# A change to a kernel

A Trainium2 kernel in Tile. Each change is traced through the code before it is run; then its result is given, and at the end why.

## The inputs

From the reference program:

~~~python
D_MODEL = 1024
BATCH = 1
SEQ = 512
DEPTH = 1
HEAD_DIM = 64
MEM_LEN = 256
NORM_EPS = 1e-6
NEG = -1e30
SCALE = HEAD_DIM ** -0.5
A_HEADS = 4
A_CONFIGS = ((128, 1), (512, 4), (2048, 16))
B_HEADS = 4
SB_BLOCK = 128
C_HEADS = 4
C_KV_HEADS = 2
C_WINDOW = 128
D_HEADS = 4
MOBA_BLOCK = 256
MOBA_TOPK = 3
MOBA_QCHUNK = 16
BAND_BLOCK = 128
REL_BUCKETS = 32
REL_MAX_DIST = 2048
A_BIAS_LO = 0
C_BIAS_LO = A_HEADS
D_BIAS_LO = A_HEADS + C_HEADS
REL_HEADS = A_HEADS + C_HEADS + D_HEADS
X_HEADS = 4
X_HEAD_DIM = 64
X_W = X_HEADS * X_HEAD_DIM
X_SCALE = X_HEAD_DIM ** -0.5
D_FF = 4 * D_MODEL
A_W = A_HEADS * HEAD_DIM
B_W = B_HEADS * HEAD_DIM
C_QW = C_HEADS * HEAD_DIM
C_KVW = C_KV_HEADS * HEAD_DIM
D_W = D_HEADS * HEAD_DIM
IN_WIDTH = 3 * A_W + 3 * B_W + C_QW + 2 * C_KVW + 3 * D_W
MIX_WIDTH = A_W + B_W + C_QW + D_W
DEPTH_2 = 2
CTX_LEN = 256
GRID_W = 64
A_WIDTH = 512
A_GROUPS = 4
CHUNK = 128
B_HEADS_2 = 8
B_QK_DIM = 64
B_V_DIM = 2 * B_QK_DIM
Q_BLOCK = 128
CONV_W = 3
def setup_inputs(seed=0):
    out = dict(first_inputs(seed))
    for name, value in second_inputs(seed + 1).items():
        if name != "x":
            out[name + "_2"] = value
    return out
def setup_inputs(seed=0):
    import zlib
    import numpy as np
    out = dict(_drawn_inputs(seed))
    spreads = {}
    factors = {'g_group': 3.155,
     'sinks': 8.0,
     'g_cross': 8.0,
     'g_mem': 8.0,
     'g_mlp': 3.232,
     'norm1_g_2': 4.537,
     'norm2_g_2': 19.636,
     'sgu_ln_g_2': 52.279,
     'sgu_b_2': 52.221,
     'q_norm_g_2': 31.46,
     'k_norm_g_2': 33.232,
     'lam_q1_2': 3.578,
     'lam_k1_2': 200.0,
     'lam_q2_2': 6.678,
     'lam_k2_2': 200.0,
     'subln_g_2': 200.0,
     'ffn_conv_b_2': 19.925}
    for name, (base, spread) in spreads.items():
        noise = np.random.default_rng([zlib.crc32(name.encode()), seed]).standard_normal(out[name].shape)
        drawn = base * np.exp(spread * noise) if base else spread * noise
        out[name] = __import__('jax').numpy.asarray(drawn.astype(out[name].dtype))
    for name, factor in factors.items():
        out[name] = (out[name] * factor).astype(out[name].dtype)
    return out
~~~

## The kernel

This version passes the check below. Parts that the changes do not touch are left out, as marked.

~~~python
import copy
import heapq
import math
from contextlib import ExitStack
import numpy as np
import concourse.bass as bass
import concourse.tile as tile
from concourse import mybir
F32 = mybir.dt.float32
F32R = mybir.dt.float32r
AF = mybir.ActivationFunctionType
ALU = mybir.AluOpType
AX = mybir.AxisListType
PSUM = bass.MemoryType.PSUM
DRAM = bass.MemoryType.DRAM
P = 128
D = 1024
KT = 8
S = 512
CT = 256
# ... lines 21 to 35 left out
        self.k, self.T, self.nt, self.which, self.wh = kern, T, T // P, which, None
class Kern:
    def __init__(self, tc, I, out, ctx):
        self.tc, self.nc, self.I, self.out, self.ctx = tc, tc.nc, I, out, ctx
# ... lines 40 to 42 left out
        self.chain, self.last_pe, self.spent = False, None, 0.0
        self.pe_log = []
    def nm(self, s):
        self.uid += 1
        return f"{s}_{self.uid}"
# ... lines 48 to 59 left out
    def load(self, dst, src, ahead=None):
# ... lines 61 to 69 left out
    def mm(self, out, lhsT, rhs, **k):
        self.spent += math.prod(out.shape[1:]) * self.c_mm * (1 if rhs.dtype == F32R else 4)
        return self.pe(self.nc.tensor.matmul(out, lhsT, rhs, **k))
    def tr(self, out, *a, **k):
        self.spent += math.prod(out.shape[1:]) * self.c_mm * 2
        return self.pe(self.nc.tensor.transpose(out, *a, **k))
    def after(self, delay, fn, res=(), need=()):
        flag = []
        self.seq += 1
        heapq.heappush(self.pend, (self.clock + delay, self.seq, fn, res, need, flag))
        return flag
# ... lines 81 to 97 left out
    def run(self, streams, share=None, chain=False, tune=None):
        self.clock, self.pend, self.chain, self.last_pe = 0.0, [], chain, None
# ... lines 100 to 104 left out
        done, wait, spent = [False] * n, [None] * n, [0.0] * n
# ... lines 106 to 124 left out
    def wchunk(self, st, src):
        nc = self.nc
        if len(src.shape) == 3:
            src = src.rearrange("p a b -> p (a b)")
        elif len(src.shape) == 4:
            src = src.rearrange("p a b c -> p (a b c)")
        total, F = src.shape[1], st.wF
        pieces = []
# ... lines 133 to 144 left out
    def proj_t(self, ps, W, X, off=0):
        mm = self.mm
# ... lines 147 to 152 left out
    def proj_ts(self, ps, W, X, off=0):
        mm = self.mm
# ... lines 155 to 162 left out
    def proj_x(self, ps, W, X, i, N):
        mm = self.mm
        sl = slice(i * P, (i + 1) * P)
# ... lines 166 to 175 left out
    def rstd_b(self, st, xs, width, mid=None):
        nc = self.nc
        T, nt, lt = st.T, st.nt, self.lat_us
# ... lines 179 to 208 left out
    def norm_hl(self, st, xs, width, gain, shift=None, mid=None):
        nc = self.nc
        lt = self.lat_us
        rb = yield from self.rstd_b(st, xs, width, mid)
        H = []
        for j, x in enumerate(xs):
# ... lines 215 to 221 left out
            else:
                nc.scalar.activation(hl[:, 0, :], t, AF.Identity, bias=shift(j), scale=1.0)
                nc.vector.scalar_tensor_tensor(hl[:, 1, :], t, shift(j), hl[:, 0, :].bitcast(F32),
                                               ALU.add, ALU.subtract)
            H.append(hl)
        yield self.pause(lt["nh"] * len(xs) * T_S(st))
        return H
    def square(self, st, sums, k, x, sl, j, scale=1.0):
# ... lines 230 to 232 left out
        for o in range(sl.start, sl.stop, w):
            q = acc[:, o:o + w] if j == 0 else st.th()
            nc.scalar.activation(q, x[:, o:o + w], AF.Square, scale=scale)
# ... lines 236 to 239 left out
    def norm_half(self, st, hf, sums, xs, H, gain, shift, r1=None):
        nc, lt = self.nc, self.lat_us
        w, nt = st.T // 2, st.nt // 2
        sl = slice(hf * w, hf * w + w)
        yield self.pause(lt["sq"] - 1.5)
        yield self.when(st.r_tp)
        ps = st.ps_tp()
        for k, (acc, *last) in enumerate(sums):
            for i in range(nt):
                c, o = 2 * (k * nt + i), i * P
                self.mm(ps[:, c:c + 2], acc[:, sl.start + o:sl.start + o + P], self.ones[:, :2], start=True, stop=False)
                self.mm(ps[:, c:c + 2], last[hf][:, o:o + P], self.ones[:, :2], start=False, stop=True)
        self.hold(st.r_tp, lt["tp"])
        two = len(sums) == 2
# ... lines 254 to 262 left out
        yield self.pause(lt["pow"])
        yield self.when(st.r_tp)
        pb = st.ps_tp()
        for i in range(nr):
            o = (i + nt) % nr if two else i
            self.mm(pb[:, i * P:(i + 1) * P], rs[:, o:o + 1].to_broadcast([P, P]), self.ident, start=True, stop=True)
        self.hold(st.r_tp, lt["nb"])
        for j, x in enumerate(xs):
            t = st.th()
            nc.vector.scalar_tensor_tensor(t, x[:, sl], gain(j), pb[:, :w], ALU.mult, ALU.mult)
            nc.scalar.activation(H[j][:, 0, sl], t, AF.Identity, bias=shift(j), scale=1.0)
            if j % 2:
                nc.scalar.activation(t, t, AF.Identity, bias=shift(j), scale=1.0)
                nc.gpsimd.tensor_tensor(H[j][:, 1, sl], t, H[j][:, 0, sl].bitcast(F32), op=ALU.subtract)
            else:
                nc.vector.scalar_tensor_tensor(H[j][:, 1, sl], t, shift(j), H[j][:, 0, sl].bitcast(F32),
                                               ALU.add, ALU.subtract)
            if two and j == 3:
                t = st.th()
                nc.scalar.activation(t, pb[:, w:2 * w], AF.Copy)
                nc.scalar.dma_start(r1[:, sl], t)
        yield
    def tail(self, st, X, weights, A, update, norm):
        T, w = st.T, st.T // 2
        for n in range(KT - st.keep):
            ps = st.ps_mm()
            self.proj_t(ps, weights(n), A)
            update(n, ps, slice(0, T))
            self.square(st, norm["sums"], 0, X[n], slice(0, T), n)
            yield
        Ws = [weights(n) for n in range(KT - st.keep, KT)]
        for hf in range(2):
            sl = slice(hf * w, hf * w + w)
            for n, W in zip(range(KT - st.keep, KT), Ws):
                ps = st.ps_mm()[:, :w]
                self.proj_t(ps, W, [a[:, :, sl] for a in A])
                update(n, ps, sl)
                self.square(st, norm["sums"], 0, X[n], sl, n)
                yield
            yield from self.norm_half(st, hf, xs=X, **norm)
    def consts(self):
        nc, I = self.nc, self.I
        cp = self.cpool = self.pool(self.ctx, "const")
        def load(name, shape, key=None, src=None):
            t = cp.tile(shape, F32, tag=name, name=name)
            self.load(t, I[key or name] if src is None else src)
# ... lines 309 to 316 stand in the diff
        nc.vector.memset(self.mhalf, -0.5)
        with self.tc.high_priority():
            self.gv1 = load("gv1", [P, 6, KT])
    def make_bias(self, st, ap):
        nc, I = self.nc, self.I
        rel = self.cload("rel", [32, 12])
        w = 640
        self.vec_d = self.dpool.tile([12, w], F32, tag="vec_d", name="vec_d")
        for a, b in ((0, 512), (512, w)):
# ... lines 326 to 329 left out
            ps = st.ps_mm()
# ... lines 331 to 339 left out
    def bias_turn(self, st, ap, r, width):
        t = ap.tile([P, 512], F32, tag="bias", bufs=2, name=self.nm("bias"))
        ps = st.ps_mm()
        self.mm(ps[:, :width], self.anti, r[:, :width], start=True, stop=True)
        self.nc.scalar.activation(t[:, :width], ps[:, :width], AF.Copy, scale=8.0)
        return t
    def block1_proj(self, st, es):
        nc, I = self.nc, self.I
        bp = self.b4pool
        lt = self.lat_us
# ... lines 350 to 353 left out
        with ExitStack() as e2:
# ... lines 355 to 358 left out
            for j in range(KT):
                x = xp.tile([P, S], F32, tag="x", bufs=8, name=self.nm("x"))
                hl = st.hl()
                with self.tc.high_priority():
                    self.load(x, I["xT"][:, j, :])
                    g = self.gv1[:, 0, j:j + 1]
                    nc.scalar.activation(hl[:, 0, :], x, AF.Copy, scale=g)
                    nc.vector.scalar_tensor_tensor(hl[:, 1, :], x, g, hl[:, 0, :].bitcast(F32), ALU.mult, ALU.subtract)
# ... lines 367 to 377 left out
        def stat():
            for i in range(4):
                for k, a in enumerate((acc, q)):
# ... lines 381 to 384 left out
            self.after(lt["pow"], spread, [(st.r_tp, lt["tp"] + 1.0)])
        def spread():
            pb = st.ps_tp()
            for i in range(4):
                self.mm(pb[:, i * P:(i + 1) * P], rs[:, i:i + 1].to_broadcast([P, P]), self.ident, start=True, stop=True)
            nc.scalar.activation(rb, pb, AF.Copy)
            spread_done.append(1)
        spread_done = []
        self.after(4.0, stat)
        yield
        def proj_pair(ci, scale=1.0):
            t = bp.tile([P, 2, 512], F32, tag="b4", bufs=6, name=self.nm("qk"))
            out = []
            for a in range(2):
                W = early.pop(ci + a, None) or self.wchunk(st, I["w1t"][ci + a])
                ps = st.ps_mm()
# ... lines 401 to 418 left out
        R = self.R = {}
# ... lines 420 to 427 left out
        tp = st.ps_tp()
# ... lines 429 to 441 left out
    def block1_attn(self, st, ap):
        nc, I = self.nc, self.I
        R, lt = self.R, self.lat_us
# ... lines 445 to 448 left out
        pair = {}
        def when(r):
            return lambda: r[0] <= self.clock
        def hold(r, us):
            r[0] = self.clock + us
            r.sort()
# ... lines 455 to 505 left out
        def softmax_head(m, t, q, k, v, off, T, width, sink=None):
# ... lines 507 to 509 left out
            pr = pair.setdefault((m, t), {})
            for i in range(4):
                lo = 0 if sink is None else max(i - 1, 0) * P
# ... lines 513 to 548 left out
        def stick_head(t, q, k, v, off):
# ... lines 550 to 552 left out
            pr = pair.setdefault((1, t), {})
# ... lines 554 to 638 left out
        qh = [(cq[:, h % 2, :], 64 * (h // 2)) for h in range(4)]
# ... lines 640 to 642 left out
    def block1_cross(self, st, ap):
        nc, I, lt = self.nc, self.I, self.lat_us
# ... lines 645 to 653 left out
        X = []
# ... lines 655 to 690 left out
        for hp in range(2):
            yt = st.ps_av()
            for h in (2 * hp, 2 * hp + 1):
                o = 64 * (h % 2)
                for i in range(4):
# ... lines 696 to 704 left out
                    nc.scalar.activation(s[:, :CT], ps[:, :CT], AF.Exp, bias=nm[:, 0:1], scale=1.0,
                                         accum_out=nm[:, 1:2])
# ... lines 707 to 721 left out
        self.X = X
    def block1_mlp(self, st):
        nc, I = self.nc, self.I
        L = self.lay[0]
        gg = self.small()
        g = lambda m: (lambda j: self.gv1[:, m, j:j + 1])
        X = self.X
        H = yield from self.norm_hl(st, X, D, g(4))
        yield
        lo = 0
# ... lines 732 to 758 left out
        st.X = X
        st.H = [st.hl() for _ in range(KT)]
# ... lines 761 to 764 left out
        nc, I = self.nc, self.I
# ... lines 766 to 792 left out
        nc.scalar.activation(th, cflat, AF.Tanh, scale=0.5)
# ... lines 794 to 798 left out
    def ada_tiles(self, l):
        cp, I, L = self.cpool, self.I, self.lay[l]
# ... lines 801 to 805 left out
    def ada(self, st, l, ap, n0=0, n1=24):
        nc, I = self.nc, self.I
        cp = self.cpool
# ... lines 809 to 811 left out
        L = self.lay[l]
        mod, adab, gn = L["mod"], L["adab"], L["gn"]
        for n in range(n0, n1):
# ... lines 815 to 823 left out
            row = ap.tile([P, 256], F32, tag="row", bufs=1, name=self.nm("row"))
            nc.scalar.activation(row, ps, AF.Copy)
            self.hold(st.r_mm, 1.0)
            yield
            yield self.pause(1.0)
            yield self.when(st.r_tp)
# ... lines 830 to 832 left out
            self.hold(st.r_tp, 0.8)
            nc.vector.tensor_tensor(mod[:, 2 * n:2 * n + 2, :], pm[:, :4].rearrange("p (b c) -> p b c", c=2),
                                    adab[:, 2 * n:2 * n + 2].unsqueeze(2).to_broadcast([P, 2, 2]), ALU.add)
            if n in (7, 19):
                key, gi, m = ("G1", 0, 1) if n == 7 else ("G2", 1, 4)
                nc.vector.scalar_tensor_tensor(L[key], mod[:, 8 * m:8 * m + 8, :], 1.0,
                                               gn[:, gi, :].unsqueeze(2).to_broadcast([P, KT, 2]), ALU.add, ALU.mult)
# ... lines 840 to 844 left out
    def layer_params(self, l):
        nc, I = self.nc, self.I
        cp = self.cpool
        L = self.lay[l]
        def bc(key, width, tag):
            t = cp.tile([P, width], F32, tag=tag, bufs=1, name=self.nm(tag))
            self.load(t, I[key][l:l + 1, :].to_broadcast([P, width]))
# ... lines 852 to 854 left out
        pr = self.mpool.tile([P, 2, 64], F32, tag="lampr", name=self.nm("lampr"))
        nc.vector.tensor_tensor(pr, lv[:, 0:2, :], lv[:, 2:4, :], ALU.mult)
        nc.vector.tensor_reduce(dd[:, 0:2], pr, AX.X, ALU.add)
        nc.scalar.activation(dd[:, 2:4], dd[:, 0:2], AF.Exp)
        nl = L["nlam"] = cp.tile([P, 1], F32, tag=f"nlam{l}", name=f"nlam{l}")
        nc.vector.tensor_tensor(nl, dd[:, 2:3], dd[:, 3:4], ALU.subtract)
# ... lines 861 to 868 left out
        lk = L["lnk"] = cp.tile([P, 1], F32, tag=f"lnk{l}", name=f"lnk{l}")
# ... lines 870 to 873 left out
        for nme, sc in (("q", 0.125), ("k", 1.0)):
            gt = bc(nme + "g", 64, f"{nme}g{l}")
            if sc != 1.0:
                nc.vector.tensor_scalar(gt, gt, sc, None, op0=ALU.mult)
# ... lines 878 to 881 left out
        L["cw"] = self.cload(f"cw{l}", [P, 4, 3], src=I["convw"][l])
        L["fcw"] = self.cload(f"fcw{l}", [P, 44, 3], src=I["ffncw"][l])
        L["fcb"] = self.cload(f"fcb{l}", [P, 44], src=I["ffncb"][l])
    def rope_params(self, l, ap):
        nc, I = self.nc, self.I
        L = self.lay[l]
        C = ap.tile([P, 4, 4, 64], F32, tag="rc", name=self.nm("rc"))
        Sn = ap.tile([P, 4, 4, 64], F32, tag="rs", name=self.nm("rs"))
        raw = [ap.tile([P, 4, 64], F32, tag="tk", bufs=4, name=self.nm("rr")) for _ in range(2)]
# ... lines 891 to 893 left out
        for g in range(4):
            gt = L["kg" if g < 2 else "qg"]
            nc.vector.tensor_tensor(C[:, :, g, :], raw[0], gt[:, None, :].to_broadcast([P, 4, 64]), ALU.mult)
            gw = gt.rearrange("p (a h f) -> p a h f", a=2, h=2)
            for hf in range(2):
                nc.vector.tensor_tensor(half(Sn[:, :, g, :])[:, :, :, hf, :], half(raw[1])[:, :, :, hf, :],
                                        gw[:, None, :, 1 - hf, :].to_broadcast([P, 4, 2, 16]), ALU.mult)
        L["rc"], L["rs"] = C, Sn
    def qk_tok(self, st, l, src, i, ap, gains=None):
        nc = self.nc
        L = self.lay[l]
        v4 = lambda t: t.rearrange("p (j d) -> p j d", j=4)
        tk = lambda nme: ap.tile([P, 256], F32, tag="tk", bufs=st.tkb, name=self.nm(nme))
        sq = tk("sq")
        nc.scalar.activation(sq, src, AF.Square)
        ss = self.small()
# ... lines 910 to 916 stand in the diff
            t2 = tk("t2")
            nc.vector.tensor_tensor(t1, src, L["rc"][:, i, :, :].rearrange("p g d -> p (g d)"), ALU.mult)
            a5 = lambda t: t.rearrange("p (j h f) -> p j h f", h=2, f=16)
            sn = L["rs"][:, i, :, :].rearrange("p g d -> p (g d)")
            for hf in range(2):
                nc.vector.tensor_tensor(a5(t2)[:, :, hf, :], a5(src)[:, :, 1 - hf, :], a5(sn)[:, :, hf, :], ALU.mult)
            nc.vector.tensor_tensor(t1, t1, t2, ALU.add)
        nc.vector.tensor_tensor(v4(t1), v4(t1), ss[:, 8:12].unsqueeze(2).to_broadcast([P, 4, 64]), ALU.mult)
        return t1
    def pause(self, us):
        t = self.clock + self.spent + us
        return lambda: self.clock >= t
    def when(self, r):
        return lambda: r[0] <= self.clock
    def hold(self, r, us):
        r[0] = self.clock + self.spent + us
        r.sort()
    def proj_tok(self, st, W, H, i, sinks):
        yield self.when(st.r_mm)
        ps = st.ps_mm()[:, :256]
        self.proj_x(ps, W, H, i, 256)
        w = 256 // len(sinks)
        for k, t in enumerate(sinks):
# ... lines 940 to 958 stand in the diff
                    yield lambda f=flags[-1 if i == 0 else max(-2, -len(flags))]: bool(f)
# ... lines 960 to 973 stand in the diff
            for i in range(nt):
                yield from self.proj_tok(st, W, H, i, [V[:, i, :]])
            for hh in range(2):
                nc.scalar.dma_start(self.vd[l][2 * c + hh], V[:, :, hh * P:(hh + 1) * P])
        yield lambda: bool(flags[-1])
    def attention(self, st, l, H, ap):
        nc, I = self.nc, self.I
        L, lt = self.lay[l], self.lat_us
        T, nt = st.T, st.nt
        lat = st.which == 0
# ... lines 984 to 1000 stand in the diff
            V = {}
            for h in range(8):
# ... lines 1003 to 1038 stand in the diff
                    if h > 0:
                        yield lambda h=h: bool(G[h - 2]["done"])
                    for k in range(2):
                        V = G[h + k]["V"] = ap.tile([P, nkt, P], F32, tag="V", bufs=3, name=self.nm("V"))
                        if lat:
                            self.load(V[:, nt:, :], vd[h + k])
                    W = self.wchunk(st, I["winv"][l, 10 + h // 2])
# ... lines 1046 to 1052 left out
        def attend():
            for h in range(8):
                g = G[h]
                yield lambda g=g: len(g["f"]) == nt and all(g["f"]) and "ready" in g
                t0 = self.clock + lt["tp"]
                yield lambda t0=t0: self.clock >= t0
# ... lines 1059 to 1088 stand in the diff
            at, turned, vf, pv = [], [], [], vflags[-1]
            def turn(b, w):
                if b == 0:
                    at.append(ap.tile([P, nkt, P], F32, tag="at", bufs=st.atb, name=self.nm("at")))
                tp = st.ps_tp()
                for j in range(w):
                    self.tr(tp[:, j * P:(j + 1) * P], p0[:, (b + j) * P:(b + j + 1) * P], self.ident)
                nc.scalar.activation(at[0][:, b:b + w, :], tp[:, :w * P].rearrange("p (j t) -> p j t", t=P), AF.Copy)
                if b + w < nkt:
                    self.after(0, lambda: turn(b + w, min(4, nkt - b - w)), [(st.r_tp, lt["tp"])])
                else:
                    turned.append(1)
                    self.after(lt["at"], lambda: (values(), vf.append(1)), [(st.r_av, lt["av"] if i == nt - 1 else 0)],
                               [pv, ysl] if i == nt - 1 else [pv])
            def values():
                if i == 0:
                    g["o"] = st.ps_av()
                for j in range(nkt):
                    self.mm(g["o"][:, sl], at[0][:, j, :], g["V"][:, j, :], start=j == 0, stop=j == nkt - 1)
                st.r_at[-1] = self.clock
# ... lines 1109 to 1112 left out
            def sub_norm():
                o, sm = g["o"], self.small()
                y = ap.tile([P, T], F32, tag="sl", bufs=1, name=self.nm("ysl"))
                for m in range(nt):
                    ms = slice(m * P, (m + 1) * P)
                    nc.scalar.activation(y[:, ms], o[:, ms], AF.Square, accum_out=sm[:, m:m + 1])
                nc.vector.tensor_tensor(dh[:, 4:4 + nt], dh[:, :nt], dh[:, :nt], ALU.mult)
                nc.vector.tensor_scalar(dh[:, 4:4 + nt], dh[:, 4:4 + nt], EPS, 1e-37, op0=ALU.mult, op1=ALU.max)
                nc.vector.scalar_tensor_tensor(sm[:, 4:4 + nt], sm[:, :nt], 1.0 / P, dh[:, 4:4 + nt], ALU.mult, ALU.add)
                nc.gpsimd.tensor_tensor(sm[:, 8:8 + nt], sm[:, 4:4 + nt], self.mhalf[:, :nt], op=ALU.pow)
                nc.vector.tensor_tensor(dh[:, 8:8 + nt], dh[:, :nt], sm[:, 8:8 + nt], ALU.mult)
                nc.vector.scalar_tensor_tensor(sm[:, 12:12 + nt], dh[:, 8:8 + nt], 2.0 ** -60.5, sm[:, 8:8 + nt],
                                               ALU.is_gt, ALU.mult)
                for m in range(nt):
                    ms = slice(m * P, (m + 1) * P)
                    nc.vector.scalar_tensor_tensor(y[:, ms], o[:, ms], sm[:, 12 + m:13 + m], L["gsub"], ALU.mult, ALU.mult)
                def turn_y():
                    tp = st.ps_tp()
                    for m in range(nt):
                        self.tr(tp[:, m * P:(m + 1) * P], y[:, m * P:(m + 1) * P], self.ident)
                    nc.scalar.activation(y, tp[:, :T], AF.Copy)
                    nc.scalar.dma_start(st.yd[:, h, :], y)
                    g["end"].append(1)
                self.after(lt["sub"], turn_y, [(st.r_tp, lt["tp"])])
            self.after(lt["soft"], lambda: turn(0, min(4, nkt)), [(st.r_tp, lt["tp"]), (st.r_at, NEVER)], [turns[-1]])
# ... lines 1138 to 1143 left out
    def gelu2(self, st, pool, ps, out, n):
# ... lines 1145 to 1149 left out
        nc.scalar.activation(a, a, AF.Tanh, scale=GELU_C)
        nc.vector.scalar_tensor_tensor(out, a, 1.0, ps, ALU.add, ALU.mult)
    def take(self, st, n):
        def f():
            if st.r_mm[0] > self.clock:
                return False
            st.r_mm[0] = self.clock + 24 * n * self.c_mm * self.lat_us["tkf"] + self.lat_us["tk"]
# ... lines 1157 to 1159 left out
    def mixer_a(self, st, l, H, mp, sp):
        nc, I = self.nc, self.I
        T, nt = st.T, st.nt
        def tl(tag, bufs, shape=None, dt=F32, pool=mp):
            return pool.tile(shape or [P, T], dt, tag=tag, bufs=bufs, name=self.nm(tag))
# ... lines 1165 to 1172 left out
        self.load(sgub, I["sgub"][l:l + 1, :].to_broadcast([P, 512]))
# ... lines 1174 to 1215 left out
        nc, I = self.nc, self.I
        T = st.T
# ... lines 1218 to 1245 left out
        nc, I = self.nc, self.I
        T = st.T
# ... lines 1248 to 1265 left out
    def mixer_sum(self, st, l, H, M):
        nc, I = self.nc, self.I
        L = self.lay[l]
        T, w = st.T, st.which
# ... lines 1270 to 1305 left out
    def mixer_b(self, st, l, H, M):
        nc, I = self.nc, self.I
        L = self.lay[l]
        T, w = st.T, st.which
        Mh = yield from self.mixer_sum(st, l, H, M)
        yield lambda: L["done"] >= 12
        X = []
# ... lines 1313 to 1321 left out
        st.X = X
    def dense_tail(self, st, l, Mh):
        nc, I = self.nc, self.I
        L = self.lay[l]
        T = st.T
        mod = lambda L, o: (lambda j: L["mod"][:, o + j, 0:1])
        with ExitStack() as es:
# ... lines 1329 to 1353 left out
            for hf in range(2):
                sl = slice(hf * (T // 2), (hf + 1) * (T // 2))
# ... lines 1356 to 1358 left out
            lo = 0
            for k, G in enumerate((7, 8, 7)):
# ... lines 1361 to 1386 left out
                else:
                    for n in range(KT):
                        ps = st.ps_mm()
                        self.proj_t(ps, down(n), hid)
                        add("hg2")(n, ps, slice(0, T))
                        yield
                lo += G
        st.X = X
    def short_conv(self, L, ci, u, ps, T):
        nc = self.nc
        nc.scalar.activation(u, ps, AF.Identity, bias=L["fcb"][:, ci:ci + 1], scale=L["fcw"][:, ci, 1:2])
        nc.vector.scalar_tensor_tensor(u[:, 1:], ps[:, :T - 1], L["fcw"][:, ci, 0:1], u[:, 1:], ALU.mult, ALU.add)
        nc.vector.scalar_tensor_tensor(u[:, :T - 1], ps[:, 1:], L["fcw"][:, ci, 2:3], u[:, :T - 1], ALU.mult, ALU.add)
    def ffn(self, st, l):
        nc, I = self.nc, self.I
        L = self.lay[l]
        T, w = st.T, st.which
        X = st.X
# ... lines 1405 to 1407 left out
        with ExitStack() as es:
            fp = self.pool(es, "ffn", side=st.side)
            lo = 0
            for G in (8, 7, 7):
                hid = []
                for n in range(lo, lo + G):
                    uv = []
                    for b in range(2):
                        ci = n + 22 * b
                        ps = st.ps_mm()[:, :T]
# ... lines 1418 to 1423 left out
                    nc.scalar.activation(th, uv[0], AF.Tanh, scale=0.5)
# ... lines 1425 to 1429 left out
                for n in range(KT):
                    hl = self.wchunk(st, I["wdown"][l, n, :, lo:lo + G, :])
                    ps = st.ps_mm()[:, :T]
# ... lines 1433 to 1435 left out
                lo += G
    def layer_norm1(self, st, l):
        nc = self.nc
        L = self.lay[l]
# ... lines 1440 to 1442 left out
        st.H = yield from self.norm_hl(st, st.X, D, lambda j: L["G1"][:, j, w:w + 1], lambda j: L["mod"][:, j, w:w + 1])
        yield
parts_cost = {0: (86.25, 18.0), 1: (75.6, 44.82, 75.0, 114.0, 23.0), 2: (420.0, 272.0, 73.6)}
def build(tc, I, out, parts=("b1", "ctx", "l0", "l1"), dbg=None):
    nc = tc.nc
    with ExitStack() as ctx:
# ... lines 1449 to 1451 left out
        K.kd = [[K.dpool.tile([P, 2, CT], F32, tag=f"kd{l}{h}", name=f"kd{l}{h}") for h in range(8)] for l in range(2)]
# ... lines 1453 to 1455 left out
        K.load(K.sink, I["sinks"].to_broadcast([P, 4]))
# ... lines 1457 to 1463 left out
        lat = Stream(K, S, 0)
        cs = Stream(K, CT, 1)
        lat.side, cs.side = "left", "right"
        lat.xd = K.dpool.tile([P, KT, S], F32, tag="xd", name="xd")
        lat.yd = K.dpool.tile([P, KT, S], F32, tag="yd", name="yd")
        cs.yd = K.dpool.tile([P, KT, CT], F32, tag="ydc", name="ydc")
        cs.xd = K.dpool.tile([P, KT, CT], F32, tag="xdc", name="xdc")
# ... lines 1471 to 1476 stand in the diff
        K.r1d = K.dpool.tile([P, S], F32, tag="r1d", name="r1d")
        lat.keep = 4
        def lat_tmp(es, halves=False, bufs=2):
            tq = K.pool(es, "tmp")
            if halves:
                lat.acc = lambda: tq.tile([P, S], F32, tag="acc", bufs=1, name=K.nm("acc"))
# ... lines 1483 to 1491 left out
        def psum(es, tag, bufs, w=512):
            pool = K.pool(es, tag, PSUM)
            return lambda: pool.tile([P, w], F32, tag=tag, bufs=bufs, name=K.nm(tag))
        def resources(mm, tp, av, pair):
            lat.r_at, cs.r_at = [0.0] * lat.atb, [0.0] * cs.atb
            K.res = [[0.0] * n for n in (mm, tp, av, pair)] + [lat.r_at, cs.r_at]
            lat.r_mm, lat.r_tp, lat.r_av, lat.r_pair = K.res[:4]
            cs.r_mm, cs.r_tp, cs.r_av, cs.r_pair = lat.r_mm, lat.r_tp, lat.r_av, lat.r_mm
        with ExitStack() as p1:
            cs.pool = cs.wpool = K.pool(p1, "cp", side="right")
            cs.wtag, cs.wbufs, cs.wF = "cw", (3, 4), 512
            cs.x = lambda: cs.pool.tile([P, CT], F32, tag="cx", bufs=8, name=K.nm("cx"))
            cs.hl = lambda: cs.pool.tile([P, 2, CT], F32R, tag="chl", bufs=8, name=K.nm("chl"))
            cs.tmp = lambda sh: cs.pool.tile(sh, F32, tag="ctmp", bufs=2, name=K.nm("ctmp"))
            K.mpool = K.pool(p1, "mem", side="right")
            lat.ps_tp, lat.ps_mm, lat.ps_av = psum(p1, "tp", 2), psum(p1, "mm", 4), psum(p1, "av", 2)
            cs.ps_mm, cs.ps_tp, cs.ps_av, cs.ps_pair = lat.ps_mm, lat.ps_tp, lat.ps_av, lat.ps_mm
            resources(4, 2, 2, 1)
            K.started = False
            def fill_a(ap):
                yield lambda: K.started
                yield from K.ada(cs, 0, ap, 0, 8)
                K.layer_params(0)
                yield from K.mem_kv(cs)
                cs.X = []
                for j in range(KT):
                    x = cs.x()
                    K.load(x, I["ctxT"][:, j, :])
                    cs.X.append(x)
                yield from K.layer_norm1(cs, 0)
            def fill_b(fil, mp, ea, M):
                Y = yield from K.mixer_c(fil, 0, cs.H, mp)
                yield from K.mixer_gate(fil, 0, cs.H, mp, M, 2, Y)
                yield lambda: K.lay[0]["done"] >= split[0] and (not split[1] or (K.lay[1] or {}).get("done", 0) >= split[1])
                ea.close()
                with ExitStack() as es:
                    Y = yield from K.mixer_a(fil, 0, cs.H, mp, K.pool(es, "sguc", side="right"))
                yield from K.mixer_gate(fil, 0, cs.H, mp, M, 0, Y)
            def fill_c(M):
                yield from K.mixer_b(cs, 0, cs.H, M)
                yield from K.ffn(cs, 0)
                yield lambda: "cw" in (K.lay[1] or {})
                yield from K.layer_norm1(cs, 1)
                turn = [0]
                def wh():
                    turn[0] += 1
                    if turn[0] % 6 < 4:
                        return cs.pool.tile([P, 2, 512], F32R, tag="cwh", bufs=4, name=K.nm("wh"))
                    t = K.apool.tile([P, 1024], F32, tag="adr", bufs=cs.adb, name=K.nm("wh"))
                    return t.bitcast(F32R).rearrange("p (a b) -> p a b", a=2)
                cs.wh = wh
                with ExitStack() as es:
                    yield from K.keys_values(cs, 1, cs.H, K.pool(es, "kv", side="right"))
                cs.wh = None
            split = [24, 0]
            def ada_b(ap):
                yield from K.ada(cs, 0, ap, 8, split[0])
                if split[1]:
                    yield from K.ada(cs, 1, ap, 0, split[1])
            def ada_c(ap):
                K.apool = ap
                if split[0] < 24:
                    yield from K.ada(cs, 0, ap, split[0], 24)
                yield from K.ada(cs, 1, ap, split[1])
# ... lines 1556 to 1558 left out
            with ExitStack() as pa:
                K.b4pool = K.pool(pa, "b4")
                with ExitStack() as pw:
                    lat_hl(pw)
                    lat_tmp(pw, bufs=5)
                    lat_w(pw, 1024, (3, 3))
                    seg([K.block1_proj(lat, pa), fill_a(K.pool(pw, "ada", side="right"))], True)
                with ExitStack() as pt:
# ... lines 1567 to 1572 left out
                    if full:
                        fil = copy.copy(cs)
                        mp = K.pool(pt, "mixc", side="right")
                        fil.wpool, fil.wtag = mp, "fw"
                        streams += K.attention(cs, 0, cs.H, K.pool(pt, "attc", side="right"))
# ... lines 1578 to 1593 left out
        if "l0" in parts:
# ... lines 1595 to 1601 left out
                yield from K.mixer_gate(fil, l, lat.H, mp, M, 2, Y)
            def dense(M):
                Mh = yield from K.mixer_sum(lat, l, lat.H, M)
                yield from K.dense_tail(lat, l, Mh)
            for l in range(2):
                if f"l{l}" not in parts:
                    continue
                M, Y = [], []
                with ExitStack() as pw:
                    lat.ps_pair, lat.ps_mm = psum(pw, "pair", 1, 1536), psum(pw, "mm", 3)
                    lat.ps_tp, lat.ps_av = psum(pw, "tp", 1), psum(pw, "av", 1)
                    resources(3, 1, 1, 1)
                    fil.ps_mm, fil.r_mm = lat.ps_mm, lat.r_mm
                    fil.wpool, fil.wtag, fil.wbufs, fil.wF = K.pool(pw, "fw", side="right"), "fw", (2, 4), 512
                    mp = K.pool(pw, "mixac", side="right")
                    fw = fil.wpool
                    with ExitStack() as pt:
                        sp = K.pool(pt, "sgu", side="right")
                        fil.wpool, fil.wbufs = sp, (3, 5)
                        K.run([sgu(mp, sp, Y)], tune=3)
                    fil.wpool, fil.wbufs = fw, (2, 4)
                    lat_w(pw, 512, (2, 5))
                    seg([*K.attention(lat, l, lat.H, K.pool(pw, "attn")), rest(mp, Y, M)], True)
                with ExitStack() as pw:
                    lat_w(pw, 1024, (2, 7))
                    lat_tmp(pw, True)
                    lat.ps_tp, lat.ps_mm = psum(pw, "tp", 2), psum(pw, "mm", 4)
# ... lines 1629 to 1633 left out
def _tile_t(w):
    k, n = w.shape
    return w.reshape(k // P, P, n // P, P).transpose(2, 1, 0, 3)
def _tile_x(w, c):
    k, n = w.shape
    return w.reshape(k // P, P, n // c, c).transpose(2, 1, 0, 3)
def _vec(g):
    return np.moveaxis(g.reshape(g.shape[:-1] + (-1, P)), -1, 0)
def prepare(inp):
# ... lines 1643 to 1690 left out
    o["ident"] = np.eye(P, dtype=f)
# ... lines 1692 to 1725 left out
    arrays, I = {}, {}
    for name, v in arrs.items():
        arrays[f"in_{name}_dram"] = v
        I[name] = nc.dram_tensor(f"in_{name}_dram", v.shape, F32, kind="ExternalInput").ap()
# ... lines 1730 to 1735 left out
~~~

## The check

Each version is built for the chip and then run in the instruction-level simulator with its race detector on. The run must end, and the outputs must be finite and agree with the reference within bounds. A version can fail by a data race, a semaphore race, a deadlock, NaN or inf, wrong values, a read of memory that it has not written, or a refusal by the build. The simulator fills memory that was never written with NaN and refuses most reads of bytes that still belong to an earlier tile. Tile gives a tile its slot at its first write; tiles of one tag take their slots in the order in which the code first writes them, while other ready work may be reordered; a deadlock over slots is found when the kernel is built.

## Change 1, to the kernel above

~~~diff
--- before.py
+++ after.py
@@ -309,8 +309,6 @@
             return t
         self.cload = load
         self.ident = load("ident", [P, P])
-        self.identr = cp.tile([P, P], F32R, tag="identr", name="identr")
-        nc.vector.tensor_copy(self.identr, self.ident)
         self.ones = cp.tile([P, P], F32, tag="ones", name="ones")
         nc.vector.memset(self.ones, 1.0)
         self.mhalf = cp.tile([P, 16], F32, tag="mhalf", name="mhalf")
@@ -910,7 +908,7 @@
         nc.vector.tensor_reduce(ss[:, 0:4], v4(sq), AX.X, ALU.add)
         nc.vector.tensor_scalar(ss[:, 4:8], ss[:, 0:4], 1.0 / 64, EPS, op0=ALU.mult, op1=ALU.add)
         nc.gpsimd.tensor_tensor(ss[:, 8:12], ss[:, 4:8], self.mhalf[:, 0:4], op=ALU.pow)
-        t1 = tk("t1")
+        t1 = ap.tile([P, 256], F32, tag="t1", bufs=st.t1b, name=self.nm("t1"))
         if gains is not None:
             nc.vector.tensor_tensor(v4(t1), v4(src), gains, ALU.mult)
         else:
@@ -940,19 +938,22 @@
             self.nc.scalar.activation(t, ps[:, k * w:(k + 1) * w], AF.Copy)
         self.hold(st.r_mm, self.lat_us["mm"])
         yield
-    def turn4(self, st, srcs):
+    def turn_split(self, st, src, hi, lo):
+        nc = self.nc
+        n = src.shape[1] // P
         tp = st.ps_tp()
-        for j, x in enumerate(srcs):
-            self.mm(tp[:, j * P:(j + 1) * P], x.rearrange("p a d -> p (a d)"), self.identr, start=True, stop=True)
-        return tp[:, :len(srcs) * P].rearrange("p (j t) -> p j t", t=P)
+        for j in range(n):
+            self.tr(tp[:, j * P:(j + 1) * P], src[:, j * P:(j + 1) * P], self.ident)
+        t = tp[:, :n * P].rearrange("p (j t) -> p j t", t=P)
+        nc.scalar.activation(hi, t, AF.Copy)
+        nc.vector.tensor_tensor(lo, t, hi.bitcast(F32), ALU.subtract)
     def keys_values(self, st, l, H, ap):
         nc, I = self.nc, self.I
         T, nt, lt = st.T, st.nt, self.lat_us
-        v4 = lambda t: t.rearrange("p (j d) -> p j d", j=4)
         gains = self.lay[l]["kg"][:, None, :].to_broadcast([P, 4, 64])
         flags = []
         for c in range(4):
-            KS = ap.tile([P, 4, T], F32R, tag="KS", bufs=1, name=self.nm("KS"))
+            KS = ap.tile([P, 2, 2, T], F32R, tag="KS", bufs=1, name=self.nm("KS"))
             W = self.wchunk(st, I["wk1"][c])
             for i in range(nt):
                 if flags:
@@ -960,14 +961,12 @@
                 t = ap.tile([P, 256], F32, tag="ts", bufs=2, name=self.nm("ts"))
                 yield from self.proj_tok(st, W, H, i, [t])
                 t = self.qk_tok(st, l, t, i, ap, gains)
-                kp = ap.tile([P, 4, 2, 64], F32R, tag="kp", bufs=3, name=self.nm("kp"))
-                nc.vector.tensor_copy(kp[:, :, 0, :], v4(t))
-                nc.vector.tensor_tensor(kp[:, :, 1, :], v4(t), kp[:, :, 0, :].bitcast(F32), ALU.subtract)
-                def later(kp=kp, i=i, KS=KS, c=c):
-                    nc.scalar.activation(KS[:, :, i * P:(i + 1) * P], self.turn4(st, [kp[:, j] for j in range(4)]), AF.Copy)
+                def later(t=t, i=i, KS=KS, c=c):
+                    sl = slice(i * P, (i + 1) * P)
+                    self.turn_split(st, t, KS[:, 0, :, sl], KS[:, 1, :, sl])
                     if i == nt - 1:
                         for hh in range(2):
-                            nc.scalar.dma_start(self.kd[l][2 * c + hh], KS[:, 2 * hh:2 * hh + 2, :].bitcast(F32))
+                            nc.scalar.dma_start(self.kd[l][2 * c + hh], KS[:, :, hh, :].bitcast(F32))
                 flags.append(self.after(lt["qk"], later, [(st.r_tp, lt["tp"])]))
             V = ap.tile([P, nt, 256], F32, tag="V", bufs=2, name=self.nm("V"))
             W = self.wchunk(st, I["winv"][l, 10 + c])
@@ -984,17 +983,14 @@
         nk = T + CT if lat else T
         nkt = nk // P
         kd, vd = self.kd[l], self.vd[l]
-        v4 = lambda t: t.rearrange("p (j d) -> p j d", j=4)
         if lat:
             self.rope_params(l, ap)
         gains = None if lat else L["kqg"]
-        pieces = []
-        for a in range(2):
-            u = 0
-            while u < nk:
-                w = min(512 - (a * nk + u) % 512, nk - u)
-                pieces.append((a, u, w))
-                u += w
+        if lat:
+            order = [(1, 0, 256, 0), (0, 0, 512, 0), (1, 0, 256, 1), (1, 0, 256, 2), (0, 0, 512, 1), (1, 256, 512, 0),
+                     (0, 0, 512, 2), (1, 256, 512, 1), (0, 512, 256, 0), (0, 512, 256, 1), (1, 256, 512, 2), (0, 512, 256, 2)]
+        else:
+            order = [(a, 0, nk, k) for k in range(3) for a in range(2)]
         G = [dict(f=[], scored=[], done=[], end=[]) for _ in range(8)]
         def project():
             flags = []
@@ -1003,36 +999,22 @@
                 g = G[h]
                 if h > 1:
                     yield lambda h=h: bool(G[h - 2]["scored"])
-                KS = g["KS"] = ap.tile([P, 2, nk], F32R, tag="KS", bufs=2, name=self.nm("KS"))
-                QH = g["QH"] = ap.tile([P, 2, T], F32R, tag="QH", bufs=2, name=self.nm("QH"))
-                QL = g["QL"] = ap.tile([P, 2, T], F32R, tag="QL", bufs=2, name=self.nm("QL"))
+                KQ = g["KQ"] = ap.tile([P, 2, 2, nk], F32R, tag="KQ", bufs=2, name=self.nm("KQ"))
                 if lat:
-                    nc.gpsimd.dma_start(KS[:, :, T:], kd[h])
+                    nc.gpsimd.dma_start(KQ[:, :, 0, T:], kd[h])
                 W = self.wchunk(st, I["winv"][l, 2 + h])
                 for i in range(nt):
                     if len(flags) >= st.tpb:
                         yield lambda f=flags[-st.tpb]: bool(f)
                     t = ap.tile([P, 256], F32, tag="ts", bufs=st.tsb, name=self.nm("ts"))
                     yield from self.proj_tok(st, W, H, i, [t])
-                    t = v4(self.qk_tok(st, l, t, i, ap, gains))
-                    kp, qh, ql = (ap.tile([P, 2, 2, 64], F32R, tag="tp", bufs=3 * st.tpb, name=self.nm(x))
-                                  for x in ("kp", "qh", "ql"))
-                    dup = t[:, 2:4, None, :].to_broadcast([P, 2, 2, 64])
-                    nc.vector.tensor_copy(kp[:, :, 0, :], t[:, 0:2, :])
-                    nc.vector.tensor_copy(qh, dup)
-                    nc.vector.tensor_tensor(kp[:, :, 1, :], t[:, 0:2, :], kp[:, :, 0, :].bitcast(F32), ALU.subtract)
-                    nc.vector.tensor_tensor(ql, dup, qh.bitcast(F32), ALU.subtract)
-                    sl = slice(i * P, (i + 1) * P)
-                    def hi(kp=kp, qh=qh, sl=sl, KS=KS, QH=QH):
-                        tp = self.turn4(st, [kp[:, 0], kp[:, 1], qh[:, 0], qh[:, 1]])
-                        nc.scalar.activation(KS[:, :, sl], tp[:, 0:2, :], AF.Copy)
-                        nc.scalar.activation(QH[:, :, sl], tp[:, 2:4, :], AF.Copy)
-                    def lo(ql=ql, sl=sl, i=i, KS=KS, QL=QL, h=h):
-                        nc.scalar.activation(QL[:, :, sl], self.turn4(st, [ql[:, 0], ql[:, 1]]), AF.Copy)
+                    t = self.qk_tok(st, l, t, i, ap, gains)
+                    def later(t=t, i=i, KQ=KQ, h=h):
+                        sl = slice(i * P, (i + 1) * P)
+                        self.turn_split(st, t, KQ[:, 0, :, sl], KQ[:, 1, :, sl])
                         if not lat and i == nt - 1:
-                            nc.scalar.dma_start(kd[h], KS.bitcast(F32))
-                    f = self.after(lt["qk"], hi, [(st.r_tp, lt["tp"] + lt["tph"])])
-                    f = self.after(lt["qk"], lo, [(st.r_tp, lt["tp"])], [f])
+                            nc.scalar.dma_start(kd[h], KQ[:, :, 0, :].bitcast(F32))
+                    f = self.after(lt["qk"], later, [(st.r_tp, lt["tp"] + lt["tph"])])
                     flags.append(f)
                     g["f"].append(f)
                 if h % 2 == 0:
@@ -1059,30 +1041,39 @@
                 for i in range(nt):
                     if len(turns) > st.ppb - 2:
                         yield lambda f=turns[2 - st.ppb]: bool(f)
-                    yield self.when(st.r_pair)
+                    yield (lambda: sum(t <= self.clock for t in st.r_pair) > 1 - lat)
                     turns.append(unit(h, i, g))
-                    self.hold(st.r_pair, lt["pair"] * nk / 768)
+                    for _ in range(2 - lat):
+                        self.hold(st.r_pair, lt["pair"] * nk / 768)
                     yield
                 g["scored"].append(1)
             yield lambda: all(g["end"] for g in G)
         def unit(h, i, g):
             sl = slice(i * P, (i + 1) * P)
-            KS, QH, QL = g["KS"], g["QH"], g["QL"]
+            KQ = g["KQ"]
             if i == 0:
                 g["dh"] = self.small()
             dh, sm = g["dh"], self.small()
-            sc = st.ps_pair()
-            for a, u, w in pieces:
-                dst = sc[:, a * nk + u:a * nk + u + w]
-                self.mm(dst, QH[:, a, sl], KS[:, a, u:u + w], start=True, stop=False)
-                self.mm(dst, QL[:, a, sl], KS[:, a, u:u + w], start=False, stop=True)
-            nc.vector.tensor_reduce(sm[:, 0:2], sc[:, :2 * nk].rearrange("p (a k) -> p a k", a=2), AX.X, ALU.max,
-                                    negate=True)
+            if lat:
+                pr = st.ps_pair()
+                sc = [pr[:, :nk], pr[:, nk:2 * nk]]
+            else:
+                sc = [st.ps_pair()[:, :nk] for _ in range(2)]
+            spent = self.spent
+            for a, u, w, k in order:
+                r = slice(64 * a, 64 * a + 64)
+                self.mm(sc[a][:, u:u + w], KQ[r, k // 2, 1, sl], KQ[r, k % 2, 0, u:u + w], start=k == 0, stop=k == 2)
+            self.spent = (spent + self.spent) / 2
+            if lat:
+                nc.vector.tensor_reduce(sm[:, 0:2], pr[:, :2 * nk].rearrange("p (a k) -> p a k", a=2), AX.X, ALU.max, negate=True)
+            else:
+                for a in range(2):
+                    nc.vector.tensor_reduce(sm[:, a:a + 1], sc[a], AX.X, ALU.max, negate=True)
             nc.vector.tensor_tensor(sm[:, 0:1], sm[:, 0:1], L["lnk"], ALU.add)
             p0 = ap.tile([P, nk], F32, tag="pp", bufs=st.ppb, name=self.nm("p0"))
             p1 = ap.tile([P, nk], F32, tag="pp", bufs=st.ppb, name=self.nm("p1"))
-            nc.scalar.activation(p0, sc[:, :nk], AF.Exp, bias=sm[:, 0:1], scale=1.0, accum_out=dh[:, i:i + 1])
-            nc.scalar.activation(p1, sc[:, nk:2 * nk], AF.Exp, bias=sm[:, 1:2], scale=1.0, accum_out=sm[:, 2:3])
+            nc.scalar.activation(p0, sc[0], AF.Exp, bias=sm[:, 0:1], scale=1.0, accum_out=dh[:, i:i + 1])
+            nc.scalar.activation(p1, sc[1], AF.Exp, bias=sm[:, 1:2], scale=1.0, accum_out=sm[:, 2:3])
             nc.vector.reciprocal(sm[:, 3:4], sm[:, 2:3])
             nc.vector.scalar_tensor_tensor(sm[:, 4:5], dh[:, i:i + 1], L["nlam"], sm[:, 3:4], ALU.mult, ALU.mult)
             nc.vector.scalar_tensor_tensor(p0, p1, sm[:, 4:5], p0, ALU.mult, ALU.add)
@@ -1471,6 +1462,7 @@
         lat.atb, lat.tkb, lat.tsb, lat.tpb, lat.ppb, lat.fub, lat.fhb, lat.gtb, lat.ub, lat.y4b = 1, 4, 3, 3, 4, 8, 10, 8, 3, 4
         cs.atb, cs.tkb, cs.tsb, cs.tpb, cs.ppb, cs.fub, cs.fhb, cs.gtb, cs.ub, cs.y4b = 1, 4, 2, 2, 3, 6, 8, 3, 3, 4
         lat.pb, lat.yb, cs.adb = 4, 3, 2
+        lat.t1b, cs.t1b = 4, 3
         def lat_hl(es):
             hp = K.pool(es, "hl")
             lat.hl = lambda: hp.tile([P, 2, S], F32R, tag="hl", bufs=8, name=K.nm("hl"))
~~~

### Trace

**Step 1. The hunks in order.**
- `consts`: drops `identr` (F32R, tag "identr") and its copy.
- `qk_tok`: `t1` leaves tag "tk" for the new tag "t1" with `bufs=st.t1b`.
- `turn4` becomes `turn_split`: PE transposes into `ps_tp`, a ScalarE copy to `hi`, a VectorE subtract to `lo`.
- `keys_values`: `KS` becomes [P,2,2,T], tag "kp" goes, the store to `kd` reads `KS[:, :, hh, :]`.
- `attention` head: `pieces` becomes `order`, tuples (a, u, w, k).
- `project`: `KS`, `QH`, `QL` and tag "tp" become one `KQ` [P,2,2,nk] with bufs=2; the load and store of `kd` are re-indexed; `hi` and `lo` merge into `later`.
- `attend` and `unit`: new wait on `r_pair`; score matmuls contract over 64 partitions `r`; the context stream takes two PSUM tiles.
- `build`: `lat.t1b, cs.t1b = 4, 3`.

**Step 2. Is `identr` still read?** Its one printed reader was `turn4`, which is removed. The diff does not touch the omitted lines, so a reader there cannot be excluded.

**Step 3. Layout after `turn_split`.** `src` is [P,256], so n = 2. In `project` the old code took `t[:, 0:2]` as keys and `t[:, 2:4]` as queries, which matches `"kg" if g < 2 else "qg"`. Block 0 is therefore [k0|k1] and block 1 is [q0|q1]. After transposition, map a lies on partitions 64a to 64a+63. `KQ[:, 0, :, sl]` receives hi and `KQ[:, 1, :, sl]` receives lo, so the axes are (hi/lo, key/query, token).

In `keys_values` all four groups are keys. Block hh holds both maps of head 2c+hh, and `KS[:, :, hh, :]` has shape [P,2,256], equal to `kd`. The context store `KQ[:, :, 0, :]` and the load `KQ[:, :, 0, T:]` use the same (hi/lo, token) form. Writers and reader of `kd` agree.

**Step 4. Unwritten bytes in `KQ`.** For lat, nk = 768 and T = 512. `later` writes columns 0 to 511 of all four planes for i = 0..3, and the DMA writes columns 512 to 767 of the key planes. Columns 512 to 767 of the query planes stay unwritten. The query read is `KQ[r, k // 2, 1, sl]`, whose last trip i = 3 covers 384:512. The gap is never read. For the context stream nk = T = 256 and everything is written.

**Step 5. Operands of `turn_split`.** The transposes are fp32 into an F32 PSUM tile, the form `turn` uses, each with its own 128 columns and no accumulation. `tensor_tensor(lo, t, hi.bitcast(F32))` has one PSUM input. The Trainium skill, "PSUM — Partial Sum Buffer", allows VectorE at most one tensor input from PSUM, which holds. It reads `hi`, so it follows the ScalarE copy by a data dependency and the two engines do not share the bank at once.

**Step 6. Arithmetic.** k = 0 is qh·kh, k = 1 is qh·kl, k = 2 is ql·kh. The old code contracted [kh;kl] against duplicated qh and ql, four terms. The dropped ql·kl term is second order in the split residual, far below the terms kept.

**Step 7. Banks of the lat pair tile.** `psum(pw, "pair", 1, 1536)` is three banks: columns 0–511, 512–1023, 1024–1535. With `sc[1] = pr[:, 768:1536]`:
- (0,0,512): columns 0–511, bank 0.
- (0,512,256): columns 512–767, bank 1.
- (1,0,256): columns 768–1023, bank 1.
- (1,256,512): columns 1024–1535, bank 2.

No matmul crosses a bank. Bank 1 holds two groups.

**Step 8. Written-bits in bank 1.** Positions in `order`: group (1,0,256) has k = 0, 1, 2 at positions 1, 3, 4. Group (0,512,256) has them at positions 9, 10, 12. The start at 9 clears the bits of bank 1 after the first group has finished at 4, and data survives the clear. Bank 0 runs at 2, 5, 7 and bank 2 at 6, 8, 11, each alone. On program order the sums are right.

**Step 9. Row tiles in bank 1.** The operands are sliced by `r = slice(64 * a, 64 * a + 64)`. The Trainium skill, "TensorE: Matmul & The Clock Gate", states that the row position comes from the operands' start partition, so a = 0 and a = 1 are row tiles 0 and 64. Both write all 128 output partitions, hence the same quadrants of bank 1.

The Trainium skill, "PSUM — Partial Sum Buffer", states that different row tiles may not access one bank at the same time and that software must synchronise them. Tile gives two TensorE instructions queue order only, and a safe form is one PSUM tile per row tile.

Does a semaphore separate position 4 (row 64) from position 9 (row 0)? Both write `pr`, one tile, at disjoint columns, and no other engine touches `pr` until `tensor_reduce` after the loop. The four matmuls at positions 5 to 8 add distance in the queue but no wait. Matmuls start and finish in program order, yet that order is what is stated to be insufficient across row tiles. The body of `pe`, with `chain` and `last_pe`, is left out. On the printed lines nothing orders the pair by a wait. The old code contracted over all 128 partitions, so this hazard is new, and it arises in every lat `unit`, first at layer 0, h = 0, i = 0.

**Step 10. The context branch.** `sc = [st.ps_pair()[:, :nk] for _ in range(2)]` takes two "mm" tiles of four, one bank per row tile. The interleaved groups have separate banks, so both the bits and the row-tile rule are respected. The wait needs `sum(...) > 1`, two free entries of `r_mm`, and two holds follow. For lat the sum must exceed 0 over one entry, with one hold.

**Step 11. Slots of "t1".** `t1` now lives until `later`. In `project`, lat waits on `flags[-3]`, so at most three are live against four slots. For cs, `flags[-2]` gives two against three. In `keys_values`, i = 0 waits on the last flag and i = 1 on `flags[-2]`, again two at most. `KQ` keeps the wait on `G[h - 2]["scored"]` with bufs=2. No cycle appears.

**Step 12. Space.** Lat bytes per partition: old `KS` 12288, `QH` and `QL` 16384, "tp" 9216, total 37888. New `KQ` 24576 and "t1" 4096, total 28672. Context attention falls from 18432 to 11264. `keys_values` swaps 6144 for 3072. PSUM pools are unchanged.

**Step 13. Weighing.** Layout, coverage, accumulation bits, slots and space close. The remaining fault is step 9: two row tiles writing bank 1 of one tile with only queue order between them. The context stream, which runs earlier, avoids it. The doubt lies in the omitted `pe` and in whether in-order completion across four matmuls counts as ordering. The forecast is a PSUM bank conflict in the first lat `unit`.

Verdict before the run: it fails with a data race (chance of passing: 42 in 100).

### Result

The version failed with a data race.

~~~text
PsumBankConflict: PSUM bank conflict (core 0): PE WRITE(pair_3060_16108) and the earlier PE WRITE(pair_3060_16108) both use PSUM bank 1, partitions 0-31, and nothing orders them: the earlier instruction is PE instruction #8588 and engine PE is only synchronized with PE instructions through #8560. PSUM collision: two Tensor Engine matmuls from different row tiles (stationary operands at SBUF partitions 64 and 0, tiling mode 64x128) write the same PSUM bank quadrant (partitions 0-127 and 0-127) without ordering. The PE array runs different row tiles of one tiling mode concurrently; on trn2 this is NRT error 1004 (PSUM_COLLISION) at 4 or more fp32 columns per matmul and silently wrong sums at 1-2 columns.
Prior Instruction I-16112 :  PE Matmult out=[dt.float32@pair_3060_16108_set+768:[[1536, 128], [1, 256]]] in=[dt.float32r@KQ_2991_15694_set+196608:[[3072, 64], [1, 256]], dt.float32r@KQ_2991_15694_set+198912:[[3072, 64], [1, 128]]] start_tensor_calc=False stop_tensor_calc=True tile_size=(64, 128) tile_position=(64, 0) 
Current Instruction I-16117 :  PE Matmult out=[dt.float32@pair_3060_16108_set+512:[[1536, 128], [1, 256]]] in=[dt.float32r@KQ_2991_15694_set+512:[[3072, 64], [1, 256]], dt.float32r@KQ_2991_15694_set+768:[[3072, 64], [1, 128]]] start_tensor_calc=True stop_tensor_calc=False tile_size=(64, 128) tile_position=(0, 0) 
~~~

## Trying a fix

Step 9 found this: I-16112 (row tile 64, columns 768–1023) and I-16117 (row tile 0, columns 512–767) share bank 1 of `pair_3060_16108`; PE is synchronized only through #8560. A VectorE maximum between them supplies the wait, without a fourth bank beside the eight already allotted.

~~~diff
--- before.py
+++ after.py
@@ -1064,7 +1064,11 @@
                 r = slice(64 * a, 64 * a + 64)
                 self.mm(sc[a][:, u:u + w], KQ[r, k // 2, 1, sl], KQ[r, k % 2, 0, u:u + w], start=k == 0, stop=k == 2)
+                if lat and (a, u, k) == (1, 0, 2):
+                    nc.vector.tensor_reduce(sm[:, 5:6], sc[1][:, :256], AX.X, ALU.max, negate=True)
             self.spent = (spent + self.spent) / 2
             if lat:
-                nc.vector.tensor_reduce(sm[:, 0:2], pr[:, :2 * nk].rearrange("p (a k) -> p a k", a=2), AX.X, ALU.max, negate=True)
+                nc.vector.tensor_reduce(sm[:, 0:1], sc[0], AX.X, ALU.max, negate=True)
+                nc.vector.tensor_reduce(sm[:, 1:2], sc[1][:, 256:], AX.X, ALU.max, negate=True)
+                nc.vector.tensor_tensor(sm[:, 1:2], sm[:, 1:2], sm[:, 5:6], ALU.min)
             else:
                 for a in range(2):
~~~

The new reduce waits for the third matmul of (1, 0, 256); `(0, 512, 256, 0)` then waits for that reduce, because Tile orders two engines on one PSUM bank even at disjoint columns. The minimum of two negated maxima is the negated row maximum. Column 5 of `sm` lies inside a tile whose columns reach 16 elsewhere. No slot or bank is added. The risks are an omitted use of column 5 and a numeric or ordering fault hidden so far. Chance of passing: 79 in 100.

The patched version passed the check.

The run confirms that the race is gone and the values agree within bounds; the patched version was not run on a chip. The patch cures the fault: the later group now waits for a VectorE read of the earlier one. It gives up the free run of the twelve matmuls, and one VectorE reduction becomes three and a minimum. The row-half matmuls and their `order` stay. The context branch already has one bank per map.

## Why change 1 failed

The rule is the one that step 9 takes from the PSUM page: different row tiles may not access one bank at once, and software must synchronise them. The old score matmuls contracted over all 128 partitions, so no two of them came from different row tiles.

By that page, overlapping writes on a chip raise error 1004; whether these two would overlap there was not tried.

The trace in hindsight. Step 9 decided it, on the bank map of step 7, and named the exact pair by positions 4 and 9. The result settles both doubts of step 13: the omitted `pe` adds no wait for this pair, and four matmuls of queue distance do not count as ordering for the checker. Steps 2 and 9 rested on left-out lines and said so; steps 10 and 11 rested on the left-out lines of `run` and those before it, while `after` itself is printed. The patched version keeps `order` and both groups in bank 1, so its pass also bears out step 8: the later start leaves the first group's data intact. Of the claim "h = 0, i = 0", the message bears out i = 0: the query operands at +768 and +198912 (196608 + 2304) start at column 0 of their planes. It does not print the layer or h, so h = 0 in layer 0 is only likely.

To carry over. When a change cuts matmul operands to partition ranges with different starts, map each output to its 512-column PSUM bank. Check that no bank quadrant is written from two row tiles of one tiling mode without a wait or an explicit drain between them, since distance in the queue is neither.
